# A change to a kernel

A Trainium2 kernel in raw Bass for eight cores. Each change is traced through the code before it is run; then its result is given, and at the end why.

## The inputs

From the reference program:

~~~python
D_MODEL = 1024
BATCH = 4
SEQ = 8192
DEPTH = 1
DEC_BATCH = 32
DEC_SEQ = 4
PAST_LEN = 16384
D_MIX = D_MODEL
D_LRU = D_MIX // 2
N_LRU_BLOCKS = 8
LRU_BLOCK = D_LRU // N_LRU_BLOCKS
CONV_WIDTH = 4
LRU_C = 8.0
D_ATTN = D_MIX - D_LRU
N_HEADS = 8
HEAD_DIM = D_ATTN // N_HEADS
DILATED_PATTERNS = ((128, 1), (512, 4), (2048, 16))
MAX_WINDOW = max(w for w, _ in DILATED_PATTERNS)
Q_BLOCK = 128
D_FF = -(-8 * D_MODEL // (3 * 256)) * 256
D_IN = 2 * D_LRU + 3 * D_ATTN
RMS_EPS = 1e-6
def setup_inputs(seed: int = 0) -> dict:
    key = jax.random.key(seed)
    ks = jax.random.split(key, 24)
    f32 = jnp.float32
    w_buf = min(MAX_WINDOW, PAST_LEN)
    nrm = lambda k, shape, s: jax.random.normal(k, shape, f32) * s
    u_a = jax.random.uniform(ks[10], (DEPTH, D_LRU), f32, minval=0.9, maxval=0.999)
    a_base = u_a ** (1.0 / LRU_C)
    lam = jnp.log(a_base) - jnp.log1p(-a_base)
    return {
        'x_prompt': nrm(ks[0], (BATCH, SEQ, D_MODEL), 1.0),
        'x_sample': nrm(ks[1], (DEC_BATCH, DEC_SEQ, D_MODEL), 1.0),
        'state_conv': nrm(ks[2], (DEPTH, DEC_BATCH, CONV_WIDTH - 1, D_LRU), 1.0),
        'state_lru': nrm(ks[3], (DEPTH, DEC_BATCH, D_LRU), 0.5),
        'cache_k': nrm(ks[4], (DEPTH, DEC_BATCH, w_buf, N_HEADS, HEAD_DIM), 1.0),
        'cache_v': nrm(ks[5], (DEPTH, DEC_BATCH, w_buf, N_HEADS, HEAD_DIM), 1.0),
        'norm_mix': 1.0 + nrm(ks[6], (DEPTH, D_MODEL), 0.01),
        'w_in': nrm(ks[7], (DEPTH, D_MODEL, D_IN), D_MODEL ** -0.5),
        'conv_w': nrm(ks[8], (DEPTH, CONV_WIDTH, D_LRU), CONV_WIDTH ** -0.5),
        'conv_b': nrm(ks[9], (DEPTH, D_LRU), 0.01),
        'lru_w_a': nrm(ks[11], (DEPTH, N_LRU_BLOCKS, LRU_BLOCK, LRU_BLOCK), LRU_BLOCK ** -0.5),
        'lru_b_a': nrm(ks[12], (DEPTH, D_LRU), 0.01),
        'lru_w_x': nrm(ks[13], (DEPTH, N_LRU_BLOCKS, LRU_BLOCK, LRU_BLOCK), LRU_BLOCK ** -0.5),
        'lru_b_x': nrm(ks[14], (DEPTH, D_LRU), 0.01),
        'lru_lambda': lam,
        'out_norm_lru': 1.0 + nrm(ks[15], (DEPTH, D_LRU), 0.01),
        'out_norm_attn': 1.0 + nrm(ks[16], (DEPTH, D_ATTN), 0.01),
        'w_out': nrm(ks[17], (DEPTH, D_MIX, D_MODEL), D_MIX ** -0.5),
        'norm_ffn': 1.0 + nrm(ks[18], (DEPTH, D_MODEL), 0.01),
        'w_gate': nrm(ks[19], (DEPTH, D_MODEL, D_FF), D_MODEL ** -0.5),
        'w_up': nrm(ks[20], (DEPTH, D_MODEL, D_FF), D_MODEL ** -0.5),
        'w_down': nrm(ks[21], (DEPTH, D_FF, D_MODEL), D_FF ** -0.5),
        'norm_final': 1.0 + nrm(ks[22], (D_MODEL,), 0.01),
    }
~~~

## The kernel

This version passes the check below. Parts that the changes do not touch are left out, as marked.

~~~python
from contextlib import ExitStack
import numpy as np
import ml_dtypes
import concourse.bass as bass
import concourse.mybir as mybir
from concourse.bass_utils import run_bass_kernel_spmd
F32 = mybir.dt.float32
BF16 = mybir.dt.bfloat16
AF = mybir.ActivationFunctionType
ALU = mybir.AluOpType
D = 1024
DL = 512
NH = 8
DH = 64
DFF = 2816
NFF = 22
DIN = 2560
TOK = 4096
SUB = 512
HALO = 4096
KVH = 2048
EPS = 1e-6
VW = NH * 65
VR = 4 * 192
SMP = 16
RING = 8
STEP = 88
UNITS = 7
NU = 4 * UNITS
TILES1 = [(0, 0), (1, 0), (1, 1), (2, 1), (2, 2), (3, 2), (3, 3), (4, 3)]
PIECES = [("kv", kc) for kc in range(8)] + [("gq", kc) for kc in range(8)] + [("wo", kc) for kc in range(8)]
# ... lines 32 to 34 left out
    def __init__(self, sem, step, known):
        self.sem = sem
        self.step = step
        self.known = known
        self.seen = {}
    def on(self, *event):
        assert event not in self.seen, event
        self.seen[event] = self.step * (len(self.seen) + 1)
        return self.sem, self.step
    def at(self, *event):
        return self.sem, (1 if self.known is None else self.known[event])
# ... lines 46 to 84 left out
def groups(n):
    out = [("u", c) for c in range(4)]
    if n >= 8:
        out += [("g", c) for c in range(4)] + [("q", c) for c in range(4)]
    if n >= 4:
        out += [("k", c) for c in range(4)]
        if n >= 12:
            out += [("w", blk) for blk in range(1 if n == SMP else 4)]
        out += [("v", blk) for blk in range(1 if n == SMP else 4)]
    if n == SMP:
        out += [("s", q) for q in range(4)]
    return out
def emit(nc, known):
    def din(name, shape, dt=F32):
        return nc.dram_tensor(name, list(shape), dt, kind="ExternalInput").ap()
    def dout(name, shape, dt=F32):
        return nc.dram_tensor(name, list(shape), dt, kind="ExternalOutput").ap()
    def dscr(name, shape, dt=BF16):
        return nc.dram_tensor(name, list(shape), dt, kind="Internal").ap()
    xs = din("xs", [HALO + TOK, D])
    flag = din("flag", [128, 1])
    validc = din("validc", [128, 48])
    x_smp = din("x_smp", [16, D])
# ... lines 108 to 133 left out
    o_y = dout("o_y", [TOK, D])
    o_ys = dout("o_ys", [16, D])
# ... lines 136 to 150 left out
    def sig(name, step=1):
        sigs[name] = Sig(st.enter_context(nc.semaphore(name)), step, known and known[name])
        return sigs[name]
    def slots(name, n):
        return [sig("%s_%d" % (name, i), 16) for i in range(n)]
    with st:
        def sb(name, shape, dt=F32):
            return st.enter_context(nc.sbuf_tensor(name, list(shape), dt))
        psum = st.enter_context(nc.psum_tensor("psum", [128, 4096], F32))
        def bank(b, n=1):
            return psum[:, b * 512:(b + n) * 512]
        def bankb(b):
            return psum[:, b * 512:(b + 1) * 512].bitcast(BF16)
# ... lines 164 to 202 left out
        def view(mem, off, shape, dt=F32):
            n = int(np.prod(shape[1:]))
            size = 4 if dt == F32 else 2
            v = mem[:, off // 2:(off + n * size) // 2]
            if dt == F32:
                v = v.bitcast(F32)
            if len(shape) == 3:
                v = v.rearrange("p (a b) -> p a b", b=shape[2])
            elif len(shape) == 4:
                v = v.rearrange("p (a b c) -> p a b c", b=shape[2], c=shape[3])
            return v
        mem_g = sb("mem_g", [128, 47104 // 2], BF16)
        x1 = view(mem_g, 0, [128, 4, D])
# ... lines 216 to 218 left out
        E = [view(mem_g, 38912 + 2048 * i, [128, 1024], BF16) for i in range(3)]
        c_xnb = [view(mem_g, 16384 + 2048 * (1 + i), [128, D], BF16) for i in range(2)]
        xres = [view(mem_g, 16384 + 6144 + 4096 * i, [128, D]) for i in range(2)]
        y_st = [view(mem_g, 16384 + 14336 + 4096 * i, [128, D]) for i in range(2)]
# ... lines 223 to 282 left out
        xres_in = slots("xres_in", 2)
        y_out = slots("y_out", 2)
# ... lines 285 to 293 left out
        pe_proj, act_proj, dve_proj = sig("pe_proj"), sig("act_proj"), sig("dve_proj")
# ... lines 295 to 297 left out
        pe_mix, act_mix, pool_mix, dve_mix = sig("pe_mix"), sig("act_mix"), sig("pool_mix"), sig("dve_mix")
        pe_ffn, act_ffn, pool_ffn, dve_ffn = sig("pe_ffn"), sig("act_ffn"), sig("pool_ffn"), sig("dve_ffn")
        pe_smp, act_smp, dve_smp = sig("pe_smp"), sig("act_smp"), sig("dve_smp")
        block = st.enter_context(nc.Block())
        def tokens(n):
            return (16, 1, 16) if n == SMP else (128, 4, SUB)
        def P(n):
            return 4 * (n % 2)
        def Q(n):
            return 4 - 4 * (n % 2)
        def u_of(n):
            return u_odd if n < 8 and n % 2 else u_main
        def tmp_of(n, c):
            return halo_t[c] if n < 8 else u_main[:, c, 3:3 + SUB]
        def xslot(n, blk):
            return blk % 2 if n <= 8 else 0
        def window(kind, j):
            return j % 2 + (2 if kind == "v" else 0)
        def gbank(n, i):
            return i % 2 if n < 8 else P(n) + i % 2
        def evac_by_act(n, kind):
            return kind in "ugs" or (kind == "v" and n != SMP) or (kind == "k" and n < 8)
        def tile_is(i):
            n, k = 8 + i // STEP, i % STEP
            return 0 <= i and k < 86 and not (n == SMP and k < 20)
        def tile_used(i):
            n, k = 8 + i // STEP, i % STEP
            if k < 12:
                return pe_proj.at(n + 1, "ugq"[k // 4], k % 4)
            if k < 16:
                return pe_proj.at(n + 1, "k", k - 12) if n + 1 < 12 else pe_proj.at(n + 1, "w", 0 if n + 1 == SMP else 3)
            if k < 20:
                return pe_proj.at(n + 1, "s", 3) if n + 1 == SMP else pe_proj.at(n + 1, "v", 3)
            if k < 64:
                return pe_ffn.at(n, "gu"[k % 2], (k - 20) // 2)
            return pe_ffn.at(n, "d", k - 64)
        def slot_of(n, k):
            return (STEP * (n - 8) + k) % RING
        def arrived(n, k):
            return ring_in[slot_of(n, k)].at(n, k)
        def sp_setup(sp):
            def one(out, in_):
                sp.dma_start(out=out, in_=in_).then_inc(*const_in.on(len(const_in.seen)))
            def few(out, in_):
                sp.dma_start(out=out, in_=in_, allow_slow_non_contiguous=True).then_inc(*const_in.on(len(const_in.seen)))
# ... lines 343 to 365 left out
            for w, src in enumerate((lru_w_a, lru_w_x)):
                for c in range(4):
                    sp.dma_start(out=bdst[w][0:64, c, 0:64], in_=src[2 * c]).then_inc(*bd_in[w].on(c, 0))
                    sp.dma_start(out=bdst[w][64:128, c, 64:128], in_=src[2 * c + 1]).then_inc(*bd_in[w].on(c, 1))
        def sp_x(sp, n, blk):
            bs, nb, NT = tokens(n)
# ... lines 372 to 387 left out
            src = x_smp[0:16, :] if n == SMP else xs[n * SUB + blk * 128:n * SUB + (blk + 1) * 128, :]
            sp.dma_start(out=xa[b][0:bs], in_=src).then_inc(*xa_in[b].on(n, blk))
        def sp_V(sp, n):
            for i in range(4):
                sp.wait_ge(*v_out[i].at(n))
            if n == 4:
                sp.wait_ge(*pool_w.at(NP1 - 1))
            if n >= 9:
                sp.wait_ge(*pe_att.at(n - 1, "pv", NU - 1))
            row = (n - 4) * SUB
            sp.dma_start(out=Vr[:, n % 5, :], in_=Vscr[row:row + SUB, :].rearrange("(p r) c -> p (r c)", r=4)).then_inc(*vr_in[n % 5].on(n))
        def sp_tile(sp, n, k):
            i = STEP * (n - 8) + k
            was = i - RING
            while was >= 0 and not tile_is(was):
                was -= RING
            if was >= 0:
                sp.wait_ge(*tile_used(was))
            if k < 20:
                src = wi_s[k]
            elif k < 64:
                src = (wu_s if k % 2 else wg_s)[(k - 20) // 2]
            else:
                src = wd_s[(k - 64) // 11, (k - 64) % 11]
            out = ring[:, slot_of(n, k), :, :] if k < 64 else ring[:, slot_of(n, k), :, :].rearrange("p a b -> p (a b)").rearrange("p (a b) -> p a b", b=512)
            sp.dma_start(out=out, in_=src).then_inc(*ring_in[slot_of(n, k)].on(n, k))
        def sp_res(sp, n, blk):
            bs, nb, NT = tokens(n)
            if blk >= 2:
                sp.wait_ge(*dve_mix.at(n, "x1", blk - 2, 1, 0))
            elif n == 8:
                sp.wait_ge(*pe_proj.at(8, "v", 3))
            else:
                sp.wait_ge(*pe_ffn.at(n - 1, "d", 21))
            src = x_smp[0:16, :] if n == SMP else xs[n * SUB + blk:(n + 1) * SUB:4, :]
            sp.dma_start(out=xres[blk % 2][0:bs], in_=src).then_inc(*xres_in[blk % 2].on(n, blk))
        def sp_y(sp, n, blk):
            bs, nb, NT = tokens(n)
            dst = o_ys[0:16, :] if n == SMP else o_y[(n - 8) * SUB + blk:(n - 7) * SUB:4, :]
            sp.wait_ge(*dve_ffn.at(n, "y", blk))
            sp.dma_start(out=dst, in_=y_st[blk % 2][0:bs]).then_inc(*y_out[blk % 2].on(n, blk))
        def sp_AC(sp, n):
            if n < SMP:
                for k in range(20):
                    sp_tile(sp, n, k)
                    if k == 7:
                        sp_res(sp, n, 0)
                        sp_res(sp, n, 1)
                    if n > 8 and k in (8, 9, 11, 13):
                        sp_y(sp, n - 1, (8, 9, 11, 13).index(k))
                    if k == 10:
                        sp_res(sp, n, 2)
                    if k == 12:
                        sp_res(sp, n, 3)
            else:
                sp_res(sp, n, 0)
                for blk in range(4):
                    sp_y(sp, n - 1, blk)
        def sp_GU(sp, n):
            if n == 7:
                for blk in range(4):
                    sp_x(sp, 9, blk)
                sp_V(sp, 7)
                sp_V(sp, 8)
                return
            if n == 8:
                for b in range(2):
                    sp.wait_ge(*cvb_out[b].at(len(PIECES) - 2 + b))
            for f in range(NFF):
                sp_tile(sp, n, 20 + 2 * f)
                sp_tile(sp, n, 21 + 2 * f)
                if f in (4, 10, 14, 18) and n + 2 <= SMP:
                    blk = (4, 10, 14, 18).index(f)
                    if blk < tokens(n + 2)[1]:
                        sp_x(sp, n + 2, blk)
                if f == 7 and n + 1 < SMP:
                    sp_V(sp, n + 1)
        def sp_DB(sp, n):
            if n == 7:
                return
            if n == 8:
                sp.wait_ge(*wd_out.at(NFF - 1))
            for k in range(64, 86):
                sp_tile(sp, n, k)
        @block.sync
        def sync_program(sp):
# ... lines 474 to 482 left out
                    sp_x(sp, n + 2, 0)
                    sp_x(sp, n + 2, 1)
                if n >= 5:
                    sp_V(sp, n - 1)
                if n == 5:
                    sp.wait_ge(*dve_setup.at("u", 6))
                    sp.wait_ge(*act_setup.at("u", 7))
                    sp.wait_ge(*pool_w.at(15))
                    for k in range(20):
                        sp.dma_start(out=wi_s[k], in_=wres[:, k, :, :]).then_inc(*wi_out.on(k))
            sp_GU(sp, 7)
            sp_DB(sp, 7)
            sp.wait_ge(*wi_out.at(19))
            for b in range(2):
                sp.wait_ge(*pool_w.at(len(PIECES) - 3 + b))
                sp.wait_ge(*cvb_out[b].at(len(PIECES) - 2 + b))
            sp.wait_ge(*pool_w.at(len(PIECES) - 1))
            for n in range(8, SMP + 1):
                sp_AC(sp, n)
                sp_GU(sp, n)
                sp_DB(sp, n)
            sp_y(sp, SMP, 0)
            sp.wait_ge(*dve_smp.at("o2"))
            sp.dma_start(out=o_lrus[:, :], in_=o2[0:4]).then_inc(*lru_out.on(0))
            sp.wait_ge(*dve_smp.at("o4"))
            sp.dma_start(out=o_lrup[:, :], in_=o4[0:1]).then_inc(*lru_out.on(1))
            sp.wait_ge(*lru_out.at(1))
            sp.wait_ge(*conv_out.at(1))
            sp.wait_ge(*y_out[0].at(SMP, 0))
            sp.wait_ge(*y_out[1].at(15, 3))
            sp.wait_ge(*f_out[0].at(SMP, "w", 0))
            sp.wait_ge(*f_out[2].at(SMP, "v", 0))
            for kind in "wv":
                sp.wait_ge(*f_out[window(kind, 3)].at(15, kind, 3))
        def tbank(n, blk):
            return 6 + blk % 2 if n <= 8 else Q(n) + 2
        def pe_T(pe, n, blk):
            bs, nb, NT = tokens(n)
            pe.wait_ge(*dve_norm.at(n, "xnb", blk))
            if n <= 8:
                if blk >= 2:
                    pe.wait_ge(*dve_norm.at(n, "xnT", blk - 2))
                elif n > 0:
# ... lines 526 to 530 left out
            elif n > 9:
                pe.wait_ge(*dve_mix.at(n - 2, "x2T", 3))
            pv = bankb(tbank(n, blk))
            for kc in range(8):
                m = pe.transpose(pv[:, kc * 128:kc * 128 + bs], xnb[blk % 2][0:bs, kc * 128:(kc + 1) * 128], ident_b[0:bs, 0:bs])
            m.then_inc(*pe_xT.on(n, blk))
        def pe_groups(pe, n, first, end):
            bs, nb, NT = tokens(n)
            every = groups(n)
            for i in range(first, min(end, len(every))):
# ... lines 541 to 543 left out
                if i == 0:
                    pe.wait_ge(*dve_norm.at(n, "xnT", nb - 1))
                if i >= deep:
                    was, wj = every[i - deep]
# ... lines 548 to 578 left out
                else:
# ... lines 580 to 583 left out
                    for kc in range(8):
                        m = pe.matmul(bank(pb)[:, 0:NT], lhsT=w[:, k0, kc, :], rhs=xnT[:, kc, 0:NT], start=(kc == 0), stop=(kc == 7))
                m.then_inc(*pe_proj.on(n, kind, j))
        def gate_bank(n, c, x):
            return (2 + 2 * (c % 2) if n < 8 else P(n)) + x
        def pe_gate(pe, n, c):
            src = s_ucb[:, c, :] if n == SMP else ucb[c % 2]
            NT = tokens(n)[2]
# ... lines 592 to 601 left out
            else:
                for was, wj in groups(n)[-2:]:
                    (pe.wait_ge(*act_proj.at(n, was, wj)) if evac_by_act(n, was) else pe.wait_ge(*dve_proj.at(n, was, wj)))
                    if was == "v" and 12 <= n < SMP:
                        pe.wait_ge(*dve_proj.at(n, was, wj))
            pe.matmul(bank(gate_bank(n, c, 0))[:, 0:NT], lhsT=Wa_bd[:, c, :], rhs=src, start=True, stop=True).then_inc(*pe_gates.on(n, "a", c))
            pe.matmul(bank(gate_bank(n, c, 1))[:, 0:NT], lhsT=Wx_bd[:, c, :], rhs=src, start=True, stop=True).then_inc(*pe_gates.on(n, "x", c))
        def pe_scores(pe, n, g):
            c, u = g // UNITS, g % UNITS
            b0 = P(n - 1)
            if g == 0:
                pe.wait_ge(*dve_proj.at(n, "k", 3))
                if n > 8:
                    pe.wait_ge(*dve_ffn.at(n - 1, "h", NFF - 1))
            else:
                pe.wait_ge(*act_att.at(n, "exp", g - 1))
# ... lines 618 to 657 left out
        def pe_ssq(pe, n):
            bs, nb, NT = tokens(n)
            sq = bank(Q(n) + 3)
            pe.wait_ge(*pool_sq.at(n, "l", 3))
            pe.wait_ge(*pool_sq.at(n, "a", 3))
            for blk in range(nb):
                ts = slice(blk * bs, (blk + 1) * bs)
                for z, src in ((0, ysl), (1, ysa)):
                    for c in range(4):
                        m = pe.matmul(sq[0:bs, 2 * blk + z:2 * blk + z + 1], lhsT=src[:, c, ts], rhs=ones_b[:, 0:1], start=(blk == 0 and z == 0 and c == 0),
                                      stop=(blk == nb - 1 and z == 1 and c == 3), skip_group_check=True)
            m.then_inc(*pe_mix.on(n, "ssq"))
        def pe_out(pe, n, blk):
            bs, nb, NT = tokens(n)
            ts = slice(blk * bs, (blk + 1) * bs)
            if blk == 0:
# ... lines 674 to 682 left out
                else:
                    pe.wait_ge(*dve_ffn.at(n - 1, "add", 1, 3))
            for h in range(2):
                if blk > 0:
                    pe.wait_ge(*dve_mix.at(n, "x1", blk - 1, h, 1))
                for z, y in ((0, ylru), (1, yatt)):
                    for c in range(4):
                        m = pe.matmul(bank(P(n) + 2 * h + z)[0:bs, :], lhsT=y[:, c, ts], rhs=w_out_bf[:, 4 * z + c, h * 512:(h + 1) * 512], start=(c == 0), stop=(c == 3))
                    m.then_inc(*pe_mix.on(n, "out", blk, h, z))
        def pe_T2(pe, n, blk):
            bs, nb, NT = tokens(n)
            pv = bankb(Q(n) + 2)
            pe.wait_ge(*dve_mix.at(n, "xnb", blk))
            if blk > 0:
                pe.wait_ge(*dve_mix.at(n, "x2T", blk - 1))
            for kc in range(8):
                m = pe.transpose(pv[:, kc * 128:kc * 128 + bs], c_xnb[blk % 2][0:bs, kc * 128:(kc + 1) * 128], ident_b[0:bs, 0:bs])
            m.then_inc(*pe_mix.on(n, "xT", blk))
# ... lines 701 to 723 left out
        def pe_GU(pe, n):
            NT = tokens(n)[2]
            if n >= 8:
                pe.wait_ge(*dve_mix.at(n, "x2T", tokens(n)[1] - 1))
            for f in range(NFF):
                if n >= 8:
                    b0 = P(n) + 2 * (f % 2)
                    for w, wait in (("g", act_ffn), ("u", dve_ffn)):
                        k = 20 + 2 * f + (w == "u")
                        pe.wait_ge(*arrived(n, k))
                        if f >= 2:
                            (pe.wait_ge(*act_ffn.at(n, "sg", f - 2)) if w == "g" else pe.wait_ge(*dve_ffn.at(n, "h", f - 2)))
                        for kc in range(8):
                            m = pe.matmul(bank(b0 + (w == "u"))[:, 0:NT], lhsT=ring[:, slot_of(n, k), kc, :], rhs=xn2T[:, kc, 0:NT], start=(kc == 0), stop=(kc == 7))
                        m.then_inc(*pe_ffn.on(n, w, f))
                if f in (3, 5, 7, 9) and n + 1 <= SMP:
                    pe_gate(pe, n + 1, (f - 3) // 2)
                if f in (8, 12, 16, 20) and n + 2 <= SMP and (f - 8) // 4 < tokens(n + 2)[1]:
                    pe_T(pe, n + 2, (f - 8) // 4)
        def pe_down(pe, n, j):
# ... lines 744 to 748 left out
            if p == 0:
                pe.wait_ge(*dve_ffn.at(n, "h", f))
            if j == 0 and n + 1 <= SMP:
                pe.wait_ge(*dve_gates.at(n + 1, "w", 3))
# ... lines 753 to 755 left out
            for blk in range(nb):
                if j == NFF:
                    pe.wait_ge(*dve_ffn.at(n, "add", 0, blk))
                m = pe.matmul(bank(Q(n) + blk)[0:bs, :], lhsT=hmid[:, f, blk * bs:(blk + 1) * bs], rhs=wd[:, (f % 2) * 512:(f % 2 + 1) * 512],
                              start=(f == 0), stop=(f == NFF - 1))
            if f % 2 == 1:
                m.then_inc(*pe_ffn.on(n, "d", i))
        def lead(g):
            return 12 + 4 * (g // UNITS) + (20 * (g - g // UNITS) + 23) // 24
# ... lines 765 to 797 left out
        def pe_smp_keys(pe, q):
            for j in range(8):
                pe.wait_ge(*ck_in[j].at(q))
                if j > 0:
                    pe.wait_ge(*act_smp.at(q, "kT", j - 1))
                elif q > 0:
                    pe.wait_ge(*act_smp.at(q - 1, "kT", 7))
                else:
                    pe.wait_ge(*dve_ffn.at(15, "h", NFF - 1))
                for c in range(4):
                    m = pe.transpose(bank(6)[:, c * 128:(c + 1) * 128], kc_f[:, j, c * 128:(c + 1) * 128], ident_f[:])
                m.then_inc(*pe_smp.on(q, "kT", j))
# ... lines 810 to 928 left out
        def act_ucb(act, n, c):
            act.wait_ge(*dve_gates.at(n, "conv", c))
            if n == SMP:
                act.activation(out=s_ucb[:, c, :], in_=s_uc[:, c, :], func=AF.Copy).then_inc(*act_gates.on(n, "ucb", c))
                return
            if c >= 2:
                act.wait_ge(*pe_gates.at(n, "x", c - 2))
            elif 0 < n <= 8:
                act.wait_ge(*pe_gates.at(n - 1, "x", c + 2))
            elif n > 8:
                act.wait_ge(*dve_att.at(n - 1, "y", 3, 1))
            act.activation(out=ucb[c % 2], in_=wu[:, c, :], func=AF.Copy).then_inc(*act_gates.on(n, "ucb", c))
        def act_tanh(act, n, c):
            NT = tokens(n)[2]
            za, zx = bank(gate_bank(n, c, 0))[:, 0:NT], bank(gate_bank(n, c, 1))[:, 0:NT]
            th = s_rr[:, c, :] if n == SMP else thr[:, c, :]
            act.wait_ge(*pe_gates.at(n, "a", c))
            if 0 < n < SMP:
                act.wait_ge(*dve_gates.at(n - 1, "scan", c))
            act.activation(out=th, in_=za, func=AF.Tanh, bias=b_a[:, c:c + 1], scale=0.5).then_inc(*act_gates.on(n, "r", c))
            act.wait_ge(*pe_gates.at(n, "x", c))
            act.activation(out=zx, in_=zx, func=AF.Tanh, bias=b_x[:, c:c + 1], scale=0.5).then_inc(*act_gates.on(n, "i", c))
        def act_decay(act, n, c):
            a = s_rr[:, c, :] if n == SMP else thr[:, c, :]
            t = s_tmp[:, c, :] if n == SMP else tmp_of(n, c)
            act.wait_ge(*act_gates.at(n, "r", c))
            act.activation(out=a, in_=a, func=AF.Exp, scale=cvec[:, c:c + 1], bias=cvec[:, c:c + 1]).then_inc(*act_gates.on(n, "a", c))
            act.wait_ge(*act_gates.at(n, "a", c))
            if 0 < n < 8:
                act.wait_ge(*dve_gates.at(n - 1, "bx", c))
            elif 8 <= n < SMP:
                act.wait_ge(*dve_gates.at(n, "carry"))
            act.activation(out=t, in_=a, func=AF.Square).then_inc(*act_gates.on(n, "sq", c))
        def act_root(act, n, c):
            t = s_tmp[:, c, :] if n == SMP else tmp_of(n, c)
            act.wait_ge(*act_gates.at(n, "sq", c))
            act.activation(out=t, in_=t, func=AF.Sqrt, scale=-0.25, bias=quarter_t[:, 0:1]).then_inc(*act_gates.on(n, "root", c))
        def act_halo(act, n):
            have = groups(n)
            def out_of(*which):
                act_groups(act, n, [g for g in which if g in have])
# ... lines 970 to 1000 left out
        def act_out_y(act, n, blk):
            bs, nb, NT = tokens(n)
            act.wait_ge(*dve_ffn.at(n, "add", 1, blk))
            if blk >= 2:
                act.wait_ge(*y_out[blk % 2].at(n, blk - 2))
            act.activation(out=y_st[blk % 2][0:bs], in_=x1[0:bs, blk, :], func=AF.Square, accum_out=ssq_y[0:bs, blk:blk + 1]).then_inc(*act_ffn.on(n, "ssq", blk))
        def act_sq_m(act, n, blk):
            bs, nb, NT = tokens(n)
            act.wait_ge(*dve_mix.at(n, "x1", blk, 1, 1))
            if blk >= 2:
                act.wait_ge(*pe_mix.at(n, "xT", blk - 2))
            act.activation(out=c_xnb[blk % 2][0:bs], in_=x1[0:bs, blk, :], func=AF.Square, accum_out=ssq_m[0:bs, blk:blk + 1]).then_inc(*act_mix.on(n, "ssq", blk))
        def act_AC(act, n):
            if n == SMP:
# ... lines 1015 to 1040 left out
        def act_GU(act, n):
            NT = tokens(n)[2]
            act.preload_act_table_set("silu_and_others")
            for f in range(NFF):
                if n >= 8:
                    act.wait_ge(*pe_ffn.at(n, "g", f))
                    if f >= 2:
                        act.wait_ge(*dve_ffn.at(n, "h", f - 2))
                    act.activation(out=sg[f % 2][:, 0:NT], in_=bank(P(n) + 2 * (f % 2))[:, 0:NT], func=AF.Silu).then_inc(*act_ffn.on(n, "sg", f))
                if n + 1 <= SMP:
# ... lines 1051 to 1056 left out
        def act_heads(act, n, c):
            act.wait_ge(*pe_att.at(n, "pv", UNITS * c + 6))
            if c >= 2:
                act.wait_ge(*dve_att.at(n, "y", c - 2, 1))
            for e in range(2):
                act.activation(out=rden[c % 2][e * 64:e * 64 + 64, :], in_=bank(P(n - 1) + 2 + e)[64 - e * 64:128 - e * 64, :], func=AF.Ln).then_inc(*act_att.on(n, "ln", c, e))
            act.wait_ge(*act_att.at(n, "ln", c, 1))
            act.activation(out=rden[c % 2], in_=rden[c % 2], func=AF.Exp, scale=-1.0).then_inc(*act_att.on(n, "rden", c))
# ... lines 1065 to 1087 left out
        def act_cache(act, q):
            for j in range(8):
                act.wait_ge(*pe_smp.at(q, "kT", j))
                if q > 0:
                    act.wait_ge(*pe_smp.at(q - 1, "qk"))
                act.activation(out=KTc[:, j, :, :], in_=bank(6).rearrange("p (c k) -> p c k", k=128), func=AF.Copy).then_inc(*act_smp.on(q, "kT", j))
            for par in range(2):
                act.wait_ge(*pe_smp.at(q, "qk"))
                if q > 0:
                    act.wait_ge(*pe_smp.at(q - 1, "pv"))
                act.activation(out=Es[:, par * 144:(par + 1) * 144], in_=bank(4 + par)[:, 0:144], func=AF.Exp, scale=0.125).then_inc(*act_smp.on(q, "E", par))
# ... lines 1099 to 1128 left out
        def dve_xnb(dve, n, blk):
            bs, nb, NT = tokens(n)
            dve.wait_ge(*pool_rstd.at(n, "r", blk))
            dve.tensor_scalar(out=xnb[blk % 2][0:bs], in0=xa[xslot(n, blk)][0:bs], scalar1=rstd_x[0:bs, blk:blk + 1], scalar2=None, op0=ALU.mult).then_inc(*dve_norm.on(n, "xnb", blk))
        def dve_xnT(dve, n, blk):
            bs, nb, NT = tokens(n)
            dve.wait_ge(*pe_xT.at(n, blk))
            if blk == 0 and n > 0:
                last = groups(n - 1)[-1]
                dve.wait_ge(*pe_proj.at(n - 1, *last))
            dve.tensor_copy(out=xnT[:, :, blk * bs:(blk + 1) * bs],
                            in_=bankb(tbank(n, blk)).rearrange("p (k t) -> p k t", t=128)[:, :, 0:bs]).then_inc(*dve_norm.on(n, "xnT", blk))
        def dve_groups(dve, n, kinds):
            bs, nb, NT = tokens(n)
            every = groups(n)
            for i, (kind, j) in enumerate(every):
# ... lines 1145 to 1147 left out
                if kind == "q":
                    dve.wait_ge(*pe_proj.at(n, kind, j))
                    if n == SMP:
                        dve.tensor_copy(out=qT[:, j, 0:NT], in_=bank(pb)[:, 0:NT]).then_inc(*dve_proj.on(n, kind, j))
# ... lines 1152 to 1154 left out
                elif kind == "k" and not evac_by_act(n, kind):
                    dve.wait_ge(*pe_proj.at(n, kind, j))
                    if n == SMP:
                        dve.tensor_copy(out=kT_s[:, j, :], in_=bank(pb)[:, 0:NT]).then_inc(*dve_proj.on(n, kind, j))
# ... lines 1159 to 1167 left out
                if kind in "vw" and n >= 12:
                    fb = window(kind, j)
                    (dve.wait_ge(*act_proj.at(n, kind, j)) if kind == "v" and n != SMP else dve.wait_ge(*pe_proj.at(n, kind, j)))
                    if j > 1:
                        dve.wait_ge(*f_out[fb].at(n, kind, j - 2))
# ... lines 1173 to 1197 left out
        def dve_carry(dve, n):
            dve.wait_ge(*dve_gates.at(n, "conv", 3))
            dve.tensor_copy(out=u_of(n + 1)[:, :, 0:3], in_=u_of(n)[:, :, SUB:SUB + 3]).then_inc(*dve_gates.on(n, "carry"))
        def dve_w(dve, n, c):
            NT = tokens(n)[2]
            w = s_uc[:, c, :] if n == SMP else wu[:, c, :]
            dve.wait_ge(*act_gates.at(n, "i", c))
            dve.scalar_tensor_tensor(out=w, in0=bank(gate_bank(n, c, 1))[:, 0:NT], scalar=1.0, in1=w, op0=ALU.add, op1=ALU.mult).then_inc(*dve_gates.on(n, "w", c))
# ... lines 1206 to 1246 left out
        def dve_add(dve, n, p):
            bs, nb, NT = tokens(n)
            dve.wait_ge(*pe_ffn.at(n, "d", 11 * p + 10))
            for blk in range(nb):
                xh = x1[0:bs, blk, p * 512:(p + 1) * 512]
                dve.tensor_tensor(out=xh, in0=bank(Q(n) + blk)[0:bs, :], in1=xh, op=ALU.add).then_inc(*dve_ffn.on(n, "add", p, blk))
        def dve_y(dve, n, blk):
            bs, nb, NT = tokens(n)
            dve.wait_ge(*pool_ffn.at(n, "r", blk))
            dve.scalar_tensor_tensor(out=y_st[blk % 2][0:bs], in0=x1[0:bs, blk, :], scalar=rstd_y[0:bs, blk:blk + 1], in1=gfin[0:bs],
                                     op0=ALU.mult, op1=ALU.mult).then_inc(*dve_ffn.on(n, "y", blk))
        def dve_ms(dve, n):
            bs, nb, NT = tokens(n)
            dve.wait_ge(*pe_mix.at(n, "ssq"))
            if n > 8:
                dve.wait_ge(*dve_mix.at(n - 1, "x1", 3, 1, 1))
            dve.tensor_scalar(out=ms_mix[0:bs, 0:2 * nb], in0=bank(Q(n) + 3)[0:bs, 0:2 * nb], scalar1=1.0 / DL, scalar2=EPS, op0=ALU.mult, op1=ALU.add).then_inc(*dve_mix.on(n, "ms"))
        def dve_x1(dve, n, blk):
            bs, nb, NT = tokens(n)
            if blk == 0:
                dve.wait_ge(*pool_mix.at(n, "r2"))
            if n > 8 and blk < 4:
                dve.wait_ge(*dve_ffn.at(n - 1, "y", blk if n < SMP else 3))
            dve.wait_ge(*xres_in[blk % 2].at(n, blk))
            for h in range(2):
                hs = slice(h * 512, (h + 1) * 512)
                dve.wait_ge(*pe_mix.at(n, "out", blk, h, 0))
                dve.scalar_tensor_tensor(out=x1[0:bs, blk, hs], in0=bank(P(n) + 2 * h)[0:bs, :], scalar=rstd_mix[0:bs, 2 * blk:2 * blk + 1], in1=xres[blk % 2][0:bs, hs],
                                         op0=ALU.mult, op1=ALU.add).then_inc(*dve_mix.on(n, "x1", blk, h, 0))
                dve.wait_ge(*pe_mix.at(n, "out", blk, h, 1))
                dve.wait_ge(*dve_mix.at(n, "x1", blk, h, 0))
                dve.scalar_tensor_tensor(out=x1[0:bs, blk, hs], in0=bank(P(n) + 2 * h + 1)[0:bs, :], scalar=rstd_mix[0:bs, 2 * blk + 1:2 * blk + 2], in1=x1[0:bs, blk, hs],
                                         op0=ALU.mult, op1=ALU.add).then_inc(*dve_mix.on(n, "x1", blk, h, 1))
        def dve_xnb2(dve, n, blk):
            bs, nb, NT = tokens(n)
            dve.wait_ge(*pool_mix.at(n, "r3", blk))
            dve.tensor_scalar(out=c_xnb[blk % 2][0:bs], in0=x1[0:bs, blk, :], scalar1=rstd_m[0:bs, blk:blk + 1], scalar2=None, op0=ALU.mult).then_inc(*dve_mix.on(n, "xnb", blk))
        def dve_x2T(dve, n, blk):
            bs, nb, NT = tokens(n)
            dve.wait_ge(*pe_mix.at(n, "xT", blk))
            dve.tensor_copy(out=xn2T[:, :, blk * bs:(blk + 1) * bs],
                            in_=bankb(Q(n) + 2).rearrange("p (k t) -> p k t", t=128)[:, :, 0:bs]).then_inc(*dve_mix.on(n, "x2T", blk))
        def dve_AC(dve, n):
            if n > 8:
# ... lines 1291 to 1309 left out
            if old:
                dve_y(dve, n - 1, 2)
            dve_xnb2(dve, n, 1)
            dve_x1(dve, n, 2)
            dve_x2T(dve, n, 1)
            if old:
                dve_y(dve, n - 1, 3)
            dve_xnb2(dve, n, 2)
            dve_x1(dve, n, 3)
            dve_groups(dve, m, [("q", 0), ("q", 1)])
            dve_xnb2(dve, n, 3)
            dve_x2T(dve, n, 2)
            dve_groups(dve, m, [("q", 2), ("q", 3), ("k", 0)])
            dve_x2T(dve, n, 3)
            dve_groups(dve, m, [g for g in groups(m) if g[0] in "kwv" and g != ("k", 0)])
        def dve_GU(dve, n):
            NT = tokens(n)[2]
            for f in range(NFF):
                if n >= 8:
                    b0 = P(n) + 2 * (f % 2)
                    dve.wait_ge(*act_ffn.at(n, "sg", f))
                    dve.wait_ge(*pe_ffn.at(n, "u", f))
                    dve.tensor_tensor(out=hmid[:, f, 0:NT], in0=sg[f % 2][:, 0:NT], in1=bank(b0 + 1)[:, 0:NT], op=ALU.mult).then_inc(*dve_ffn.on(n, "h", f))
                if n + 1 <= SMP:
                    if f in (4, 6, 8, 10):
                        dve_w(dve, n + 1, (f - 4) // 2)
                    if f in (0, 2, 4, 6):
                        dve_conv(dve, n + 1, f // 2)
                    if f == 7 and n + 1 < SMP:
                        dve_carry(dve, n + 1)
                if n + 2 <= SMP:
                    if f in (6, 10, 14, 18) and (f - 6) // 4 < tokens(n + 2)[1]:
                        dve_xnb(dve, n + 2, (f - 6) // 4)
                    if f in (9, 13, 17, 21) and (f - 9) // 4 < tokens(n + 2)[1]:
                        dve_xnT(dve, n + 2, (f - 9) // 4)
        def dve_heads(dve, n, c):
            dve.wait_ge(*act_att.at(n, "rden", c))
            for e in range(2):
                po = slice(e * 64, e * 64 + 64)
                dve.tensor_tensor(out=yatt[po, c, :], in0=bank(P(n - 1) + 2 + e)[po, :], in1=rden[c % 2][po, :], op=ALU.mult).then_inc(*dve_att.on(n, "y", c, e))
        def dve_mask(dve, n, g):
            u = g % UNITS
            dve.wait_ge(*act_att.at(n, "exp", g))
# ... lines 1353 to 1402 left out
        def dve_smp_end(dve):
            dve.wait_ge(*pe_smp.at(3, "pv"))
            dve.reciprocal(out=s_rz[64:65, 0:128], in_=bank(7)[64:65, 0:128]).then_inc(*dve_smp.on("rz"))
            dve.tensor_copy(out=s_otmp[0:64, 0:128], in_=bank(7)[0:64, 0:128]).then_inc(*dve_smp.on("o"))
            dve.wait_ge(*dve_smp.at("o"))
            dve.wait_ge(*pe_smp.at("one"))
            for h in range(NH):
                c, po = h // 2, (h % 2) * 64
                dve.tensor_tensor(out=yatt[po:po + 64, c, 0:16].rearrange("p (s q) -> p s q", q=4),
                                  in0=s_otmp[0:64, 0:128].rearrange("p (s h q) -> p s h q", h=8, q=4)[:, :, h, :],
                                  in1=bank(4)[0:64, 0:128].rearrange("p (s h q) -> p s h q", h=8, q=4)[:, :, h, :], op=ALU.mult).then_inc(*dve_smp.on("head", h))
# ... lines 1414 to 1460 left out
        def pool_x(pool, n, blk):
            bs = tokens(n)[0]
            pool.wait_ge(*act_ssq.at(n, "ssq", blk))
            if n > 0 and blk == 0:
                pool.wait_ge(*dve_norm.at(n - 1, "xnb", 3))
            r = rstd_x[0:bs, blk:blk + 1]
            pool.tensor_scalar(out=r, in0=ssq_x[0:bs, blk:blk + 1], scalar1=1.0 / D, scalar2=EPS, op0=ALU.mult, op1=ALU.add).then_inc(*pool_rstd.on(n, "ms", blk))
            pool.wait_ge(*pool_rstd.at(n, "ms", blk))
            pool.tensor_tensor(out=r, in0=r, in1=mhalf[0:bs, 0:1], op=ALU.pow).then_inc(*pool_rstd.on(n, "r", blk))
        def pool_y(pool, n, blk):
            bs = tokens(n)[0]
            r = rstd_y[0:bs, blk:blk + 1]
            pool.wait_ge(*act_ffn.at(n, "ssq", blk))
            pool.tensor_scalar(out=r, in0=ssq_y[0:bs, blk:blk + 1], scalar1=1.0 / D, scalar2=EPS, op0=ALU.mult, op1=ALU.add).then_inc(*pool_ffn.on(n, "ms", blk))
            pool.wait_ge(*pool_ffn.at(n, "ms", blk))
            pool.tensor_tensor(out=r, in0=r, in1=mhalf[0:bs, 0:1], op=ALU.pow).then_inc(*pool_ffn.on(n, "r", blk))
        def pool_m(pool, n, blk):
            bs = tokens(n)[0]
            r = rstd_m[0:bs, blk:blk + 1]
            pool.wait_ge(*act_mix.at(n, "ssq", blk))
            pool.tensor_scalar(out=r, in0=ssq_m[0:bs, blk:blk + 1], scalar1=1.0 / D, scalar2=EPS, op0=ALU.mult, op1=ALU.add).then_inc(*pool_mix.on(n, "ms", blk))
            pool.wait_ge(*pool_mix.at(n, "ms", blk))
            pool.tensor_tensor(out=r, in0=r, in1=mhalf[0:bs, 0:1], op=ALU.pow).then_inc(*pool_mix.on(n, "r3", blk))
        def pool_load(pool, i):
# ... lines 1485 to 1489 left out
            if i < NP1:
                if i >= 3:
                    pool.wait_ge(*pool_w.at(i - 3))
                src = {"kv": w_in[rows, 1536:2560], "gq": w_in[rows, 512:1536], "wo": w_out[rows, :]}[p[0]]
                pool.dma_start(out=wst[i % 3], in_=src).then_inc(*wst_in[i % 3].on(i))
            else:
                if i >= NP1 + 3:
# ... lines 1497 to 1502 left out
        def pool_piece(pool, i):
# ... lines 1504 to 1507 left out
            if i < NP1:
# ... lines 1509 to 1512 left out
                else:
                    k0 = 12 if p[0] == "kv" else 4
                    out, gain = wres[:, k0:k0 + 8, kc, :], g_mix[:, kc:kc + 1]
                    src = wst[i % 3].rearrange("p (c d) -> p c d", c=8)
                pool.tensor_scalar(out=out, in0=src, scalar1=gain, scalar2=1.0, op0=ALU.mult, op1=ALU.mult).then_inc(*pool_w.on(i))
            else:
                t = p[2]
# ... lines 1520 to 1525 left out
                pool.wait_ge(*pool_w.at(i))
                pool.dma_start(out=(wg_s if p[0] == "g" else wu_s)[8 * t:8 * t + cn // 128, :, kc, :].rearrange("f p n -> p f n"),
                               in_=cv_b[b][:, 0:cn].rearrange("p (f n) -> p f n", n=128)).then_inc(*cvb_out[b].on(i))
            pool_load(pool, i + 3)
        def pool_stores(pool, n):
            bs, nb, NT = tokens(n)
            for (kind, j) in groups(n):
                if kind in "vw" and n >= 12:
                    fb = window(kind, j)
                    if n == SMP:
                        dst = (o_vnew if kind == "v" else o_knew)[0:16, :]
                    else:
                        row = (n - 12) * SUB + j * bs
                        dst = (o_vwin if kind == "v" else o_kwin)[row:row + bs, :]
                    pool.wait_ge(*dve_proj.at(n, kind, j))
                    pool.dma_start(out=dst, in_=f32st[fb][0:bs]).then_inc(*f_out[fb].on(n, kind, j))
                if kind == "v" and n != SMP:
                    row = (n - 4) * SUB + j * 128
                    pool.wait_ge(*act_proj.at(n, "v", j))
                    pool.wait_ge(*dve_proj.at(n, "valid", j))
                    pool.dma_start(out=Vscr[row:row + 128, :], in_=V1[:, (4 * n + j) % 5, :]).then_inc(*v_out[j].on(n))
        def pool_AC(pool, n):
            if n == SMP:
                for blk in range(4):
                    pool_y(pool, n - 1, blk)
            elif n > 8:
                pool_y(pool, n - 1, 0)
            pool.wait_ge(*dve_mix.at(n, "ms"))
            pool.tensor_tensor(out=rstd_mix[:, 0:2 * tokens(n)[1]], in0=ms_mix[:, 0:2 * tokens(n)[1]], in1=mhalf[:, 0:2 * tokens(n)[1]], op=ALU.pow).then_inc(*pool_mix.on(n, "r2"))
            if n == SMP:
                pool_m(pool, n, 0)
                return
            for blk in range(4):
                if n > 8 and blk < 3:
                    pool_y(pool, n - 1, blk + 1)
                pool_m(pool, n, blk)
            if n + 1 == SMP:
                pool_cache(pool, 0)
            pool_stores(pool, n + 1)
        def pool_GU(pool, n):
            if n + 2 <= SMP:
                for blk in range(tokens(n + 2)[1]):
                    pool_x(pool, n + 2, blk)
        def pool_DB(pool, n):
            m = n + 1
            if m > SMP:
                return
            NT = tokens(m)[2]
            if m < 15:
                pool.wait_ge(*pe_xT.at(m + 1, 3))
            elif m == 15:
                pool.wait_ge(*pe_xT.at(SMP, 0))
            else:
                pool.wait_ge(*f_out[0].at(SMP, "w", 0))
                pool.wait_ge(*f_out[2].at(SMP, "v", 0))
            for c in range(4):
                pool.wait_ge(*dve_gates.at(m, "ylru", c))
                pool.tensor_tensor(out=ysl[:, c, 0:NT], in0=ylru[:, c, 0:NT], in1=ylru[:, c, 0:NT], op=ALU.mult).then_inc(*pool_sq.on(m, "l", c))
            if m == SMP:
                for q in range(1, 4):
                    pool_cache(pool, q)
                pool.wait_ge(*dve_smp.at("head", 7))
            for c in range(4):
                if m < SMP:
                    pool.wait_ge(*dve_att.at(m, "y", c, 1))
                pool.tensor_tensor(out=ysa[:, c, 0:NT], in0=yatt[:, c, 0:NT], in1=yatt[:, c, 0:NT], op=ALU.mult).then_inc(*pool_sq.on(m, "a", c))
        def pool_cache(pool, q):
            if q == 0:
                pool.wait_ge(*pe_att.at(15, "pv", NU - 1))
                for i in range(4):
                    pool.wait_ge(*v_out[i].at(15))
                pool.memset(vcs, 1.0).then_inc(*pool_w.on("ones v"))
                pool.memset(vN, 1.0).then_inc(*pool_w.on("ones"))
            for b in range(4):
                for (j, rows) in ((b, slice(1536 + 128 * b, 1536 + 128 * (b + 1))), (4 + b, slice(b, 2048, 16))):
                    if q > 0:
                        pool.wait_ge(*pe_smp.at(q - 1, "kT", j))
                        pool.wait_ge(*dve_smp.at(q - 1, "vc", j))
                    pool.dma_start(out=kc_f[:, j, :], in_=ck[q, rows, :]).then_inc(*ck_in[j].on(q))
                    pool.dma_start(out=vc_f[:, j, :], in_=cv[q, rows, :]).then_inc(*cvv_in[j].on(q))
        @block.gpsimd
        def pool_program(pool):
# ... lines 1608 to 1628 left out
                            pool.dma_start(out=wd_s[:, f // 2, :, f % 2, :].rearrange("h p n -> p h n"),
                                           in_=w_down[f * 128:(f + 1) * 128, :].rearrange("p (h n) -> p h n", h=2)).then_inc(*wd_out.on(f))
                        if n >= 4:
                            pool_stores(pool, n)
                        if n < 7:
                            pool_x(pool, n + 2, 0)
                            pool_x(pool, n + 2, 1)
                    for _ in range(3 if n < 4 else 2):
                        pool_piece(pool, i)
                        i += 1
            pool_stores(pool, 8)
            while i < len(PIECES):
                pool_piece(pool, i)
                i += 1
            pool_GU(pool, 7)
            pool_DB(pool, 7)
            for n in range(8, SMP + 1):
                pool_AC(pool, n)
                pool_GU(pool, n)
                pool_DB(pool, n)
            pool_y(pool, SMP, 0)
            pool.wait_ge(*act_smp.at("o1"))
            pool.dma_start(out=o_convs[:, :], in_=o1[0:12]).then_inc(*conv_out.on(0))
            pool.wait_ge(*act_smp.at("o3"))
            pool.dma_start(out=o_convp[:, :], in_=o3[0:3]).then_inc(*conv_out.on(1))
    return {name: s.seen for name, s in sigs.items()}
def build_nc():
    counts = emit(bass.Bass("TRN2", target_bir_lowering=False), None)
    nc = bass.Bass("TRN2", target_bir_lowering=False)
    emit(nc, counts)
    return nc
_NC_CACHE = {}
def kernel(**inputs):
    f32 = np.float32
    inp = {k: np.asarray(v) for k, v in inputs.items()}
    xp = inp["x_prompt"].astype(f32, copy=False)
    consts = _consts()
    if "nc" not in _NC_CACHE:
        _NC_CACHE["nc"] = build_nc()
    nc = _NC_CACHE["nc"]
    in_maps = []
    for c in range(8):
        b, half = c // 2, c % 2
        xs = np.zeros((HALO + TOK, D), f32)
# ... lines 1673 to 1697 left out
    R = res.results
# ... lines 1699 to 1725 left out
~~~

## The check

Each version is built for the chip and then run in the instruction-level simulator with its race detector on. The run must end, and the outputs must be finite and agree with the reference within bounds. A version can fail by a data race, a semaphore race, a deadlock, NaN or inf, wrong values, a read of memory that it has not written, or a refusal by the build. The simulator fills memory that was never written with NaN and refuses most reads of bytes that still belong to an earlier tile. The race detector takes semaphore waits and drains, with what follows from them, as order. Queue order serves between TensorE's matmuls and transposes, except in the row-tile case below; on another engine it does not order a compute instruction's write after an earlier compute instruction's read, whatever the distance. It also counts as data races, when nothing orders them, two engines on one PSUM bank and 32-partition quadrant, reads included; two matmuls from different row tiles of one tiling mode into one bank and quadrant; and two Pool instructions in which different Q7 cores both read or both write the same 16 partitions, the cores being counted from each operand's start partition. A wait on an engine's compute instruction covers its earlier compute instructions. Most reads of SBUF or PSUM bytes last written under another tensor's name are refused, padding included.

## Change 1, to the kernel above

~~~diff
--- before.py
+++ after.py
@@ -411,38 +411,10 @@
                 src = wd_s[(k - 64) // 11, (k - 64) % 11]
             out = ring[:, slot_of(n, k), :, :] if k < 64 else ring[:, slot_of(n, k), :, :].rearrange("p a b -> p (a b)").rearrange("p (a b) -> p a b", b=512)
             sp.dma_start(out=out, in_=src).then_inc(*ring_in[slot_of(n, k)].on(n, k))
-        def sp_res(sp, n, blk):
-            bs, nb, NT = tokens(n)
-            if blk >= 2:
-                sp.wait_ge(*dve_mix.at(n, "x1", blk - 2, 1, 0))
-            elif n == 8:
-                sp.wait_ge(*pe_proj.at(8, "v", 3))
-            else:
-                sp.wait_ge(*pe_ffn.at(n - 1, "d", 21))
-            src = x_smp[0:16, :] if n == SMP else xs[n * SUB + blk:(n + 1) * SUB:4, :]
-            sp.dma_start(out=xres[blk % 2][0:bs], in_=src).then_inc(*xres_in[blk % 2].on(n, blk))
-        def sp_y(sp, n, blk):
-            bs, nb, NT = tokens(n)
-            dst = o_ys[0:16, :] if n == SMP else o_y[(n - 8) * SUB + blk:(n - 7) * SUB:4, :]
-            sp.wait_ge(*dve_ffn.at(n, "y", blk))
-            sp.dma_start(out=dst, in_=y_st[blk % 2][0:bs]).then_inc(*y_out[blk % 2].on(n, blk))
         def sp_AC(sp, n):
             if n < SMP:
                 for k in range(20):
                     sp_tile(sp, n, k)
-                    if k == 7:
-                        sp_res(sp, n, 0)
-                        sp_res(sp, n, 1)
-                    if n > 8 and k in (8, 9, 11, 13):
-                        sp_y(sp, n - 1, (8, 9, 11, 13).index(k))
-                    if k == 10:
-                        sp_res(sp, n, 2)
-                    if k == 12:
-                        sp_res(sp, n, 3)
-            else:
-                sp_res(sp, n, 0)
-                for blk in range(4):
-                    sp_y(sp, n - 1, blk)
         def sp_GU(sp, n):
             if n == 7:
                 for blk in range(4):
@@ -501,7 +473,6 @@
                 sp_AC(sp, n)
                 sp_GU(sp, n)
                 sp_DB(sp, n)
-            sp_y(sp, SMP, 0)
             sp.wait_ge(*dve_smp.at("o2"))
             sp.dma_start(out=o_lrus[:, :], in_=o2[0:4]).then_inc(*lru_out.on(0))
             sp.wait_ge(*dve_smp.at("o4"))
@@ -1328,6 +1299,9 @@
                 if n >= 8:
                     b0 = P(n) + 2 * (f % 2)
                     dve.wait_ge(*act_ffn.at(n, "sg", f))
+                    if f == 13 and n > 8:
+                        dve.wait_ge(*y_out[0].at(n - 1, 2))
+                        dve.wait_ge(*y_out[1].at(n - 1, 3))
                     dve.wait_ge(*pe_ffn.at(n, "u", f))
                     dve.tensor_tensor(out=hmid[:, f, 0:NT], in0=sg[f % 2][:, 0:NT], in1=bank(b0 + 1)[:, 0:NT], op=ALU.mult).then_inc(*dve_ffn.on(n, "h", f))
                 if n + 1 <= SMP:
@@ -1544,20 +1518,45 @@
                     pool.wait_ge(*act_proj.at(n, "v", j))
                     pool.wait_ge(*dve_proj.at(n, "valid", j))
                     pool.dma_start(out=Vscr[row:row + 128, :], in_=V1[:, (4 * n + j) % 5, :]).then_inc(*v_out[j].on(n))
+        def pool_res(pool, n, blk):
+            bs, nb, NT = tokens(n)
+            if blk >= 2:
+                pool.wait_ge(*dve_mix.at(n, "x1", blk - 2, 1, 0))
+            elif n == 8:
+                pool.wait_ge(*pe_proj.at(8, "v", 3))
+            else:
+                pool.wait_ge(*pe_ffn.at(n - 1, "d", 21))
+            src = x_smp[0:16, :] if n == SMP else xs[n * SUB + blk:(n + 1) * SUB:4, :]
+            pool.dma_start(out=xres[blk % 2][0:bs], in_=src).then_inc(*xres_in[blk % 2].on(n, blk))
+        def pool_out(pool, n, blk):
+            bs, nb, NT = tokens(n)
+            dst = o_ys[0:16, :] if n == SMP else o_y[(n - 8) * SUB + blk:(n - 7) * SUB:4, :]
+            pool.wait_ge(*dve_ffn.at(n, "y", blk))
+            pool.dma_start(out=dst, in_=y_st[blk % 2][0:bs]).then_inc(*y_out[blk % 2].on(n, blk))
         def pool_AC(pool, n):
             if n == SMP:
+                pool_res(pool, n, 0)
                 for blk in range(4):
                     pool_y(pool, n - 1, blk)
-            elif n > 8:
-                pool_y(pool, n - 1, 0)
+                for blk in range(4):
+                    pool_out(pool, n - 1, blk)
+            else:
+                pool_res(pool, n, 0)
+                pool_res(pool, n, 1)
+                if n > 8:
+                    pool_y(pool, n - 1, 0)
             pool.wait_ge(*dve_mix.at(n, "ms"))
             pool.tensor_tensor(out=rstd_mix[:, 0:2 * tokens(n)[1]], in0=ms_mix[:, 0:2 * tokens(n)[1]], in1=mhalf[:, 0:2 * tokens(n)[1]], op=ALU.pow).then_inc(*pool_mix.on(n, "r2"))
             if n == SMP:
                 pool_m(pool, n, 0)
                 return
             for blk in range(4):
-                if n > 8 and blk < 3:
-                    pool_y(pool, n - 1, blk + 1)
+                if n > 8:
+                    pool_out(pool, n - 1, blk)
+                    if blk < 3:
+                        pool_y(pool, n - 1, blk + 1)
+                if blk < 2:
+                    pool_res(pool, n, blk + 2)
                 pool_m(pool, n, blk)
             if n + 1 == SMP:
                 pool_cache(pool, 0)
@@ -1647,6 +1646,7 @@
                 pool_GU(pool, n)
                 pool_DB(pool, n)
             pool_y(pool, SMP, 0)
+            pool_out(pool, SMP, 0)
             pool.wait_ge(*act_smp.at("o1"))
             pool.dma_start(out=o_convs[:, :], in_=o1[0:12]).then_inc(*conv_out.on(0))
             pool.wait_ge(*act_smp.at("o3"))
~~~

### Trace

1. The hunks, in diff order.
   - SP loses `sp_res` and `sp_y`, and `sp_AC` keeps only the tile loop (`xres`, `y_st`, `xres_in`, `y_out`). The waits removed from SP are `dve_mix "x1"`, `pe_proj (8,"v",3)`, `pe_ffn "d" 21` and `dve_ffn "y"`.
   - `sync_program` loses `sp_y(sp, SMP, 0)`.
   - `dve_GU` gains, at f = 13 and n > 8, waits on `y_out[0].at(n - 1, 2)` and `y_out[1].at(n - 1, 3)`.
   - Pool gains `pool_res` and `pool_out`, with the same waits and DMAs, and `pool_AC` is reordered, with a branch for SMP.
   - `pool_program` gains `pool_out(pool, SMP, 0)` after `pool_y(pool, SMP, 0)`.

2. Operands of the moved DMAs. `xres` and `y_st` are SBUF views and the other sides are DRAM, fp32 to fp32. The Trainium skill's DMA page allows plain copies from the GpSimd queue, and the increment stays 16 through `slots`. Nothing here is illegal.

3. Semaphore values. `y_out[0]` is registered in the order (8,0), (8,2), (9,0), ..., (15,2), (16,0). In the new code `pool_AC(9)` registers (8,0..3), `pool_AC(16)` registers (15,0..3), and the tail registers (16,0). The values therefore run 16, 32, and so on as before, with (16,0) at 16·17 = 272. `xres_in[0]` takes (8,0), (8,2), ..., (16,0), also unchanged. All increments of each semaphore now come from one queue, and every event named by an `at` still has an `on`.

4. The wait at f = 13. `y_st[0]` starts at byte 16384 + 14336 = 30720 of `mem_g` and `y_st[1]` at 34816, ending at 38912, where `E` begins. `hmid`'s own line is left out; if it is a [128, 22, 512] bf16 view at 16384, it ends at 38912 and slices f = 14 to 21 lie on `y_st`. The new wait stands before slice 13, so under that placement it covers all of these slices. It also orders the next `act_out_y(n, 0)` after the old stores, by way of DVE's "add". The placement itself rests on a left-out line.

5. `xres` reuse, middle trip n = 10. `pool_res(10,0)` and `pool_res(10,1)` wait for `pe_ffn (9,"d",21)`. `pool_res(10,2)` waits for `dve_mix (10,"x1",0,1,0)`, the last instruction of block 0 that reads `xres[0]`; the h = 0 read precedes it on DVE, and the wait covers it. The z = 1 instruction reads `x1` instead. DVE had waited for `xres_in[0]` before those reads, so the increments of blocks 0 and 2 are not in flight together. No overlap shows.

6. Can the ordinary trip of `pool_AC` block itself? With n = 9 the queue is: res 0, res 1, `pool_y(8,0)`, wait "ms", "r2"; then out(8,0), `pool_y(8,1)`, res 2, m 0; then out(8,1), `pool_y(8,2)`, res 3, m 1; then out(8,2), `pool_y(8,3)`, m 2; then out(8,3), m 3.
   - `act_out_y(8,2)` waits for `y_out[0].at(8, 0)`. out(8,0) stands before `pool_y(8,2)`, so the store can land first.
   - `act_out_y(8,3)` waits for `y_out[1].at(8, 1)`. out(8,1) stands before `pool_y(8,3)`.
   - res 2 waits for x1 of block 0, which needs "r2", res 0 and `dve_ffn (8,"y",0)`; all are issued earlier or depend on `pool_y(8,0)`.
   - out(8,2) needs DVE's "y" 2, which the printed part of `dve_AC` puts before `dve_xnb2(dve, n, 1)`; that one needs m 1, already issued.
   - out(8,3) needs "y" 3, after `dve_x1(dve, n, 2)`, which needs res 2, also issued.
   The start of `dve_AC` is left out, but the printed waits form no cycle in this trip.

7. First trip, n = 8. res 0 and res 1 wait for `pe_proj.at(8, "v", 3)`. `pool_stores(pool, 8)` already waited for `act_proj (8,"v",3)` on this queue, so that event is not held by Pool. No `pool_out` runs because n > 8 is false. This trip moves on.

8. Last trip, n = SMP = 16. The new order on Pool is `pool_res(pool, n, 0)`, then `for blk in range(4): pool_y(pool, n - 1, blk)`, and only after that `for blk in range(4): pool_out(pool, n - 1, blk)`. Does any `pool_y` need a store that stands behind it?
   - `pool_y(15,0)` waits for `act_ffn.at(15, "ssq", 0)`. `act_out_y(15,0)` has no `y_out` wait, so it can be met; `pool_y(15,1)` likewise.
   - `pool_y(15,2)` executes `pool.wait_ge(*act_ffn.at(n, "ssq", blk))` with blk = 2. Its only producer is `act_out_y(15,2)`, which first executes `act.wait_ge(*y_out[blk % 2].at(n, blk - 2))`, that is `y_out[0].at(15, 0)`.
   - The only producer of that event is the DMA in `pool_out(15,0)`, which stands on Pool after `pool_y(15,2)` and `pool_y(15,3)`.

9. Can another increment satisfy the wait? `y_out[0]` gets 16 per store; after (8,0) to (14,2) there are 14 stores, so it holds 224. (15,0) is the fifteenth, and the wait asks for 240. No other instruction increments it: `sp_y` is gone, and (15,2) and (16,0) are later still on Pool. The value stays at 224.

10. Does the order in left-out `act_AC` or `act_DB` matter? Wherever `act_out_y(15,2)` is called, its own wait is unconditional for blk >= 2, and "ssq" (15,2) cannot be incremented before it. The cycle is Pool at `pool_y(15,2)`, ACT at `act_out_y(15,2)`, and back to Pool's unissued `pool_out(15,0)`. In the earlier code SP issued `sp_y(15,0)` on a queue of its own after `dve_ffn (15,"y",0)`, and that freed ACT; the move to Pool removes this independence.

11. Remaining places. In the tail, `pool_out(16,0)` follows `pool_y(16,0)` and needs only DVE's "y" (16,0); SP's final waits on `y_out` name events that still exist. The removed SP waits could have ordered other SP transfers by transitivity, but `sp_tile` carries its own `tile_used` and `sp_V` its own waits; those in `sp_x` are partly left out, so nothing is claimed for it.

12. Weighing. Steps 4 and 11 leave possible ordering gaps that no printed line turns into a fault. Step 8 gives a three-link wait cycle that holds on every schedule, reached at the start of the sample tile after all eight prompt tiles have run. The forecast is that the run stops there, with Pool waiting for ACT's third square sum and ACT waiting for Pool's first output store.

Verdict before the run: it deadlocks (chance of passing: 3 in 100).

### Result

The version deadlocked.

~~~text
DeadlockException: Deadlock detected!
simulate(): machine quiescent with 5 timeline(s) still parked — deadlock:
  Core 0: PL waits for ACT, ACT waits for PL.
  Core 0: PL is stuck at I-26521 (EventSemaphore, just before kernel.py:1448): act_ffn (Sem183) is 206 and must be >= 207. ACT I-20814 (Activation, kernel.py:977) would add 1, but comes 1 instruction after I-20813, where ACT is stuck; 24 more instructions would add to it.
  Core 0: ACT is stuck at I-20813 (EventSemaphore, just before kernel.py:977): y_out_0 (Sem120) is 224 and must be >= 240. PL I-26530 (DMACopy, kernel.py:1535) would add 16, but comes 9 instructions after I-26521, where PL is stuck; 2 more instructions would add to it.
  Core 0: DVE is stuck at I-24799 (EventSemaphore, just before kernel.py:1227): pool_ffn (Sem184) is 60 and must be >= 62. PL I-26522 (TensorScalarPtr, kernel.py:1448) would add 1, but comes 1 instruction after I-26521, where PL is stuck; 5 more instructions would add to it.
  Core 0: SP is stuck at I-1719 (EventSemaphore, just before kernel.py:413): pe_ffn (Sem182) is 528 and must be >= 529. PE I-16815 (Matmult, kernel.py:708) would add 1, but comes 18 instructions after I-16797, where PE is stuck; 65 more instructions would add to it.
  Core 0: PE is stuck at I-16797 (EventSemaphore, just before kernel.py:670): dve_mix (Sem181) is 201 and must be >= 206. DVE I-24807 (TensorScalarPtr, kernel.py:1245) would add 1, but comes 8 instructions after I-24799, where DVE is stuck; 5 more instructions would add to it.
~~~

## Trying a fix

Step 8 of the trace found this fault. Pool needs `act_ffn` 207, which is "ssq" (15,2); ACT needs `y_out_0` 240, which is `pool_out(15,0)`. A repair can issue each store before the second `pool_y` after it, as the ordinary trip already does.

~~~diff
--- before.py
+++ after.py
@@ -1539,5 +1539,4 @@
                 for blk in range(4):
                     pool_y(pool, n - 1, blk)
-                for blk in range(4):
                     pool_out(pool, n - 1, blk)
             else:
~~~

Stores (15,0) and (15,1) now precede `pool_y` 2 and 3, so ACT's two `y_out` waits can be met. Registration order and totals stay the same. Pool now waits for DVE's "y" of each block before the next `pool_y`. That is safe if left-out `dve_AC` keeps them in block order, and "y" 3 must precede `dve_x1(16,0)`, which waits for it. A race in the unreached sample tile remains the main risk. Chance of passing: 91 in 100.

The patched version passed the check.

The run confirms the order that the patch restores for the check; the patched version was not run on a chip. The patch cures the cycle and keeps the moved DMAs. Some order is extra: `pool_y(15,1)` now waits for DVE's "y" (15,0). The forecast for the patch rested on the left-out part of `dve_AC`.

## Why change 1 failed

The rule that decides the case follows from the code and the message: a queue cannot pass its own unmet wait, so no instruction that a wait needs, directly or through another engine, may stand behind it on the same queue.

Before the change the stores were on SP's queue, where no `pool_y` wait stood in front of them.

A chip would hang too: the Trainium skill's page on debugging hangs names unsatisfiable semaphore waits as a cause (not run).

The trace in hindsight. The forecast was right. Step 8 decided it, and step 9's count gave the two values that ACT's line reports. Step 10's cycle is the one the message names.

Step 4 rested on the left-out line for `hmid`, and step 6 on the left-out start of `dve_AC`. The patched version keeps the f = 13 waits and the ordinary trip unchanged, and its pass shows that neither leaves a fault that the check reports. It does not prove the placement of `hmid`, nor that the f = 13 waits are needed. Step 11's doubt about `sp_x` is settled for the check in the same way.

To carry over. When instructions move onto another queue, follow each wait on that queue back through its producer's own waits, in every branch, the last trip included, and check that no instruction they need stands later on the same queue.
